# A change to a kernel

A Trainium2 kernel in raw Bass. Each change is traced through the code before it is run; then its result is given, and at the end why.

## The inputs

From the reference program:

~~~python
D_MODEL = 1024
BATCH = 1
SEQ = 512
DEPTH = 2
CHUNK = 64
Q_BLOCK = 128
HEAD_DIM = 64
N_GROUP_HEADS = 4
GROUP_WIDTH = N_GROUP_HEADS * HEAD_DIM
N_GROUPS = 4
D_MIX = N_GROUPS * GROUP_WIDTH
ROPE_THETA = 500000.0
RET_THETA = 10000.0
KV_RANK = 128
IDX_HEADS = 8
IDX_DIM = 64
TOPK_MAX = 256
DIFF_HALF = HEAD_DIM // 2
EPS = 1e-6
IN_SIZES = (
    GROUP_WIDTH, KV_RANK, IDX_HEADS * IDX_DIM, IDX_DIM, IDX_HEADS, GROUP_WIDTH,
    GROUP_WIDTH, GROUP_WIDTH, GROUP_WIDTH, GROUP_WIDTH,
    GROUP_WIDTH, GROUP_WIDTH, GROUP_WIDTH, GROUP_WIDTH,
    GROUP_WIDTH, GROUP_WIDTH, GROUP_WIDTH, GROUP_WIDTH,
)
D_IN = 14 * GROUP_WIDTH + KV_RANK + IDX_HEADS * IDX_DIM + IDX_DIM + IDX_HEADS
kernel_name = 'hybrid_head_group_streaming_encoder'
_drawn_inputs = setup_inputs
def setup_inputs(seed: int = 0) -> dict:
    key = jax.random.key(seed)
    ks = jax.random.split(key, 20)
    f32 = jnp.float32
    def nrm(k, shape, scale):
        return jax.random.normal(k, shape, f32) * scale
    def gain(k, shape):
        return 1.0 + 0.02 * jax.random.normal(k, shape, f32)
    x = jax.random.normal(ks[0], (BATCH, SEQ, D_MODEL), f32)
    offs = jax.random.randint(ks[1], (BATCH, 1), 0, 4096, dtype=jnp.int32)
    positions = (jnp.arange(SEQ, dtype=jnp.int32)[None, :] + offs).astype(jnp.int32)
    return {
        'x': x,
        'positions': positions,
        'norm_g': gain(ks[2], (DEPTH, D_MODEL)),
        'w_in': nrm(ks[3], (DEPTH, D_MODEL, D_IN), D_MODEL ** -0.5),
        'kv_norm_g': gain(ks[4], (DEPTH, KV_RANK)),
        'w_kv_up': nrm(ks[5], (DEPTH, KV_RANK, 2 * HEAD_DIM), KV_RANK ** -0.5),
        'q_norm_a': gain(ks[6], (DEPTH, HEAD_DIM)),
        'k_norm_a': gain(ks[7], (DEPTH, HEAD_DIM)),
        'ret_norm_g': gain(ks[8], (DEPTH, GROUP_WIDTH)),
        'q_norm_c': gain(ks[9], (DEPTH, DIFF_HALF)),
        'k_norm_c': gain(ks[10], (DEPTH, DIFF_HALF)),
        'lam_q1': nrm(ks[11], (DEPTH, DIFF_HALF), 0.1),
        'lam_k1': nrm(ks[12], (DEPTH, DIFF_HALF), 0.1),
        'lam_q2': nrm(ks[13], (DEPTH, DIFF_HALF), 0.1),
        'lam_k2': nrm(ks[14], (DEPTH, DIFF_HALF), 0.1),
        'subln_g': gain(ks[15], (DEPTH, HEAD_DIM)),
        'w_out': nrm(ks[16], (DEPTH, D_MIX, D_MODEL), D_MIX ** -0.5),
    }
def setup_inputs(seed=0):
    import zlib
    import numpy as np
    out = dict(_drawn_inputs(seed))
    spreads = {}
    factors = {'kv_norm_g': 8.0,
     'q_norm_a': 8.0,
     'k_norm_a': 8.0,
     'ret_norm_g': 6.845,
     'q_norm_c': 8.0,
     'k_norm_c': 7.89,
     'lam_k1': 2.752,
     'lam_q2': 4.357,
     'lam_k2': 6.69,
     'subln_g': 8.0}
    for name, (base, spread) in spreads.items():
        noise = np.random.default_rng([zlib.crc32(name.encode()), seed]).standard_normal(out[name].shape)
        drawn = base * np.exp(spread * noise) if base else spread * noise
        out[name] = __import__('jax').numpy.asarray(drawn.astype(out[name].dtype))
    for name, factor in factors.items():
        out[name] = (out[name] * factor).astype(out[name].dtype)
    return out
~~~

## The kernel

This version passes the check below. Parts that the changes do not touch are left out, as marked.

~~~python
import math
from contextlib import ExitStack
import numpy as np
import concourse.bass as bass
from concourse import mybir
SEQ, D_MODEL, DEPTH, CHUNK, P = 512, 1024, 2, 64, 128
HEAD, HEADS, WIDTH = 64, 4, 256
KV_RANK, IDX_HEADS, DIFF_HALF, TOPK = 128, 8, 32, 128
EPS = 1e-6
TILES = SEQ // P
KT = D_MODEL // P
ROPE_THETA, RET_THETA = 500000.0, 10000.0
F_A, F_C, F_B = 8, 4, 32
ROT_A, ROT_C, ROT_B = slice(0, 8), slice(8, 12), slice(12, 44)
FREQS = F_A + F_C + F_B
GROUPS = [
    ("A0", [(0, 256), (896, 960)]),
    ("A1", [(256, 384), (960, 968)]),
    ("A2", [(384, 896)]),
    ("C0", [(2248, 2760)]),
    ("C1", [(2760, 3272)]),
    ("D0", [(3272, 3784)]),
    ("D1", [(3784, 4296)]),
    ("A3", [(968, 1224)]),
    ("B0", [(1224, 1736)]),
    ("B1", [(1736, 2248)]),
    ("O0", 512),
    ("O1", 512),
]
NAMES = [n for n, _ in GROUPS]
COLS = [c if isinstance(c, int) else sum(b - a for a, b in c) for _, c in GROUPS]
OFFSETS = [KT * sum(COLS[:g]) for g in range(len(GROUPS) + 1)]
SLICES = [(g, k) for g in range(len(GROUPS)) for k in range(KT)]
RAW = 3
SPLIT = 3
PAIRS = len(SLICES) // 2
PER_SLOT = PAIRS // RAW
VECS = {}
# ... lines 39 to 43 left out
N_VEC = VECS["one_minus"][1]
CONSTS = {}
# ... lines 46 to 49 left out
N_CONST = CONSTS["freq"][1]
RSQ = {}
# ... lines 52 to 54 left out
MASKED = -1e30
INVALID = -3.0e38
TAKEN = -3.4e38
SLOT = ("slot",)
WORK_AT = {1: 0, 2: 256, 3: 640}
D_AT = {0: 0, 1: 512, 2: 896, 3: 1152}
def schedule():
    s = []
    sliced = [0]
    def slices(n):
        for i in range(sliced[0], sliced[0] + n):
            s.append(("slice", i))
            if i + 2 < len(SLICES):
                s.append(("split", i + 2))
        sliced[0] += n
    def group_end(name):
        return (NAMES.index(name) + 1) * KT - sliced[0]
    def weave(steps, name):
        n, slots, done, at = group_end(name), steps.count(SLOT), 0, 0
        for step in steps:
            if step == SLOT:
                at += 1
                while done * slots < n * at:
                    slices(1)
                    done += 1
            else:
                s.append(step)
    s += [("xT", 0, 0), ("split", 0), ("xT", 0, 1), ("xT", 0, 2), ("split", 1), ("xT", 0, 3), ("xT", 1, 0), ("xT", 1, 1)]
    slices(1)
    s += [("xT", 1, 2)]
    slices(1)
    s += [("xT", 1, 3), ("h_stats",)]
    slices(2)
    s += [("rsq", "h"), ("h_rs",), ("lam",)]
    slices(2)
    s += [("rs_row",)]
    slices(10)
    s += [("a_sq",)]
    slices(1)
    s += [("rsq", "a")]
# ... lines 95 to 117 left out
    def take(n):
        n = max(n, 0)
        out, top[:] = top[:n], top[n:]
        return out
    units = [("C", t, hp) for t in range(TILES) for hp in range(2)]
    att = [("att_s", *units[0]), ("att_e", *units[0]), SLOT] + take(2) + [SLOT, ("att_c", *units[0])]
    for i, u in enumerate(units):
        if i + 1 < len(units):
            att += [("att_s", *units[i + 1])]
        att += [("att_t", *u, 0), ("att_t", *u, 2)]
        if i + 1 < len(units):
            att += [("att_e", *units[i + 1])]
        if i == 1:
            att += [("gate", "C")]
        if i == 2:
            att += [("gated", "C")]
        if i == 6:
            att += [("gate", "D")]
        att += take(2) + [SLOT, ("att_v", *u, 0), ("att_v", *u, 2)] + take(2) + [SLOT]
        if i + 1 < len(units):
            att += [("att_c", *units[i + 1])]
    weave(att, "A3")
    d = []
    for h in range(HEADS):
        a = ("A", h, 0)
        d += take(len(top) - 16 * (3 - h))
        d += [("att_s", *a), ("dz", h, 3), ("dz", h, 2)] + take(1)
        if h == 0:
            d += [("gate", "A"), ("gated", "D")]
        d += [SLOT] + take(1)
        if h:
            d += [("dpv", h - 1)]
        d += [("att_e", *a)] + take(1)
        if h > 1:
            d += [("b_rope", 2 * (h - 2))]
        d += [SLOT, ("da", h, 3), ("da", h, 2), ("dz", h, 1), ("dz", h, 0), ("att_t", *a, 0), ("att_t", *a, 1)]
        if h == 0:
            d += [("gated", "A"), ("y_sq",)]
        d += take(1)
        d += [SLOT] + ([("rsq", "y")] if h == 0 else [("c_post",)] if h == 1 else []) + [("att_c", *a)]
        d += [("att_v", *a, 0), ("att_t", *a, 2), ("att_v", *a, 1), ("att_t", *a, 3), SLOT, ("da", h, 1), ("da", h, 0)]
        d += [("att_v", *a, 2), ("att_v", *a, 3)]
        if h > 1:
            d += [("b_rope", 2 * (h - 2) + 1)]
    cut = [i for i, x in enumerate(d) if x == ("b_rope", 0)][0]
    weave(d[:cut], "B0")
# ... lines 164 to 179 left out
SCHEDULE = schedule()
FREE_BANKS = (4, 5, 6, 7)
OUT_ORDER = ("C", "D", "A", "B")
MAPS = {"A": (0, 1, 2, 3), "C": (0, 2)}
# ... lines 184 to 206 left out
    for step in SCHEDULE:
        if step[0] == "da":
            order.append(kept.pop(("dz", *step[1:])))
        for key in fills_of(step):
# ... lines 211 to 221 left out
TURN = turns()
UNITS = [s[1:] for s in SCHEDULE if s[0] == "att_s"]
PT_AT = {s[1:]: n for n, s in enumerate([s for s in SCHEDULE if s[0] == "att_t"])}
PV_AT = {s[1:]: n for n, s in enumerate([s for s in SCHEDULE if s[0] == "att_v"])}
assert list(PT_AT) == list(PV_AT)
GATES = [s[1] for s in SCHEDULE if s[0] == "gate"]
IDX = [s for s in SCHEDULE if s[0] == "idx"]
DZ = {s[1:]: n for n, s in enumerate([s for s in SCHEDULE if s[0] == "dz"])}
DA = {s[1:]: n for n, s in enumerate([s for s in SCHEDULE if s[0] == "da"])}
RSQ_AT = {s[1]: n for n, s in enumerate([s for s in SCHEDULE if s[0] == "rsq"])}
Y_AT = {"A": 0, "B": 256, "C": 512, "D": 768}
V_AT = {"C": 0, "D": 1, "B": 2}
SPLITS = [s[1] for s in SCHEDULE if s[0] == "split"]
assert SPLITS == list(range(len(SLICES)))
def encoder(nc, x, pos, w, norm_g, vecs, w_kv, consts, out):
    f32, f32r, i32 = mybir.dt.float32, mybir.dt.float32r, mybir.dt.int32
    ACT, ALU, AX = mybir.ActivationFunctionType, mybir.AluOpType, mybir.AxisListType.X
    ctx = ExitStack()
    with ctx:
        def sb(name, *shape, dt=f32):
            return ctx.enter_context(nc.sbuf_tensor(name, [P, *shape], dt))
        def sem(name):
            return ctx.enter_context(nc.semaphore(name))
        X = sb("X", TILES, D_MODEL)
        hT = [sb(f"hT_{part}", KT, SEQ, dt=f32r) for part in ("hi", "lo")]
        WR = sb("WR", RAW, 2 * 512)
        WS = [sb(f"WS_{part}", SPLIT, 512, dt=f32r) for part in ("hi", "lo")]
        AH = sb("AH", TILES, 15, HEAD)
        CW = sb("CW", TILES, KV_RANK + IDX_HEADS)
        VA = sb("VA", TILES, HEAD)
        AT = sb("AT", 8, SEQ)
        QK = sb("QK", TILES, 512)
        QKT = sb("QKT", 4, SEQ)
        V = sb("V", 3, TILES, WIDTH)
        G = sb("G", TILES, D_MODEL)
        L = sb("L", 2, 4, SEQ)
        PT = sb("PT", 2, TILES, P)
        DL = sb("DL", 2, 1280)
        WORK = sb("WORK", 1152)
        T = sb("T", 2, SEQ)
        GE = sb("GE", TILES, WIDTH)
        C = sb("C", N_CONST)
        VEC = sb("VEC", N_VEC)
        NG = sb("NG", KT)
        WKV = sb("WKV", 2 * HEAD)
        COS = sb("COS", TILES, FREQS)
        SIN = sb("SIN", TILES, FREQS)
        SS = sb("SS", 128)
        VAR = sb("VAR", 128)
        RS = sb("RS", 128)
        NEWT = sb("NEWT", 128)
        M8 = sb("M8", 8)
        MX = sb("MX", 2, 4)
        NM = sb("NM", 2, 4)
        SUM = sb("SUM", 2, 4)
        RINV = sb("RINV", 2, 4)
        RHO = sb("RHO", 2, 2)
        LAM = sb("LAM", 8)
        SG = sb("SG", HEAD)
        MU = sb("MU", 16)
        YT = sb("YT", WIDTH)
        DT = AT[:, 4:8, :]
        DAT = AH[:, :, :, :].rearrange("p t h d -> p (t h d)")[:, 0:2560].rearrange("p (b n) -> p b n", b=2)
        YC = AH[:, :, :, :].rearrange("p t h d -> p (t h d)")[:, 2560:3584].rearrange("p (t n) -> p t n", t=TILES)
        SQ = L[:, :, :, :].rearrange("p a b n -> p (a b n)")[:, 2048:4096]
        SQY = T[:, :, :].rearrange("p a n -> p (a n)").rearrange("p (t n) -> p t n", t=TILES)
        H32 = PT
        CKT = PT[:, 0, :, :]
        R = DL[:, :, 0:SEQ]
        RSB = DL[:, 0, 768:1280]
        SD = DL[:, :, 0:SEQ].rearrange("p b (h q) -> p b h q", h=HEADS)
        KS = T[:, :, :].rearrange("p a n -> p (a n)").rearrange("p (t h d) -> p t h d", t=TILES, h=HEADS)
        STATE = QK[:, :, :].rearrange("p t n -> p (t n)")[:, 1024:1792].rearrange("p (t s n) -> p t s n", t=3, s=2)
        YB = QK[:, :, :].rearrange("p t n -> p (t n)")[:, 0:1024].rearrange("p (t n) -> p t n", t=TILES)
        early = SQ
        ANG, TURNS_ = (early[:, a:a + TILES * FREQS].rearrange("p (t f) -> p t f", t=TILES) for a in (0, 256))
        POS = early[:, 512:516]
        POS_I = early[:, 516:520].bitcast(i32)
        PS = [ctx.enter_context(nc.psum_tensor(f"PS{b}", [P, 512], f32)) for b in range(8)]
        def const(name):
            a, b = CONSTS[name]
            return C[:, a:b]
        def vec(name):
            a, b = VECS[name]
            return VEC[:, a:b]
        IDENT = const("ident")
        x_in = [sem(f"x_in{t}") for t in range(TILES)]
        const_in = sem("const_in")
        setup_dve = sem("setup_dve")
        setup_act = sem("setup_act")
        tables_ready = sem("tables_ready")
        weights_in = [sem(f"weights_in{i}") for i in range(RAW)]
        raw_free = sem("raw_free")
        layer_done = sem("layer_done")
        layer_cleared = sem("layer_cleared")
# ... lines 317 to 320 left out
        vecs_in = sem("vecs_in")
# ... lines 322 to 324 left out
        h_hi_ready = sem("h_hi_ready")
# ... lines 326 to 332 left out
        var_ready = sem("var_ready")
# ... lines 334 to 338 left out
        c_roped = sem("c_roped")
# ... lines 340 to 347 left out
        gate_clamped = sem("gate_clamped")
        sigmoid_ready = sem("sigmoid_ready")
        gate_ready = sem("gate_ready")
# ... lines 351 to 362 left out
        def tok(t, n=1):
            return slice(t * P, (t + n) * P)
        def wait_filled(e, key):
            b, _, f = TURN[key]
            e.wait_ge(bank_filled[b], f)
            return PS[b]
        def wait_copied(e, key):
            b, n, _ = TURN[key]
            e.wait_ge(bank_drained[b], n + 1)
        def drains(ins, key):
            ins.then_inc(bank_drained[TURN[key][0]], 1)
        def wait_projected(e, name):
            for t in range(TILES):
                wait_copied(e, ("proj", name, t))
        def wait_h_split(e, j, t):
            e.wait_ge((h_lo_dve, h_lo_pool)[t % 2], 2 * j + t // 2 + 1)
        def wait_slice_used(e, i):
            g, k = SLICES[i]
            if k == KT - 1:
                wait_filled(e, ("proj", NAMES[g], TILES - 1))
            else:
                e.wait_ge(slice_used, i - g + 1)
        def raw(i):
            n = COLS[SLICES[i][0]]
            return WR[:, i // 2 % RAW, (i % 2) * n:(i % 2 + 1) * n]
        def chain(e, s):
            count = [0]
            def note(ins):
                count[0] += 1
                ins.then_inc(s, 1)
            def settle():
                if count[0]:
                    e.wait_ge(s, count[0])
            def link(ins):
                note(ins)
                settle()
            return link, note, settle
        def head_view(a, b):
            return AH[:, :, a:b, :]
        def map_operands(kind, t, hp, m):
            n = (t + 1) * P
            if kind == "C":
                rows = slice(32 * m, 32 * m + 32)
                return QKT[rows, hp, tok(t)], QKT[rows, 2 + hp, 0:n], n
            base = 64 * (m % 2)
            rows = slice(base, base + 64)
            return AT[rows, m // 2, tok(t)], AT[rows, 3 if base == 0 else 2, 0:n], n
        def probs_counts(u):
            return 4 * (UNITS.index(u) + 1)
        C_UNITS = [u for u in UNITS if u[0] == "C"]
        SETUP = 11
        block = ctx.enter_context(nc.Block())
        @block.sync
        def _(sp):
            sp.dma_start(C[:, :], consts).then_inc(const_in, 16)
            sp.dma_start(POS_I[:, :], pos).then_inc(const_in, 16)
            for t in range(TILES):
                sp.dma_start(X[:, t, :], x[tok(t), :]).then_inc(x_in[t], 16)
            sp.sem_inc(raw_free, RAW)
            with sp.Fori(0, DEPTH) as l:
                for j in range(PAIRS):
                    g, k = SLICES[2 * j]
                    n = COLS[g]
                    sp.wait_ge(raw_free, l * PAIRS + (j + 1))
                    sp.dma_start(WR[:, j % RAW, 0:2 * n],
                                 w[l][:, OFFSETS[g] + k * n:OFFSETS[g] + (k + 2) * n]).then_inc(weights_in[j % RAW], 16)
            sp.wait_ge(layer_done, 4 * DEPTH)
            for t in range(TILES):
                sp.dma_start(out[tok(t), :], X[:, t, :]).then_inc(stored, 16)
            sp.wait_ge(stored, 16 * TILES)
        @block.tensor
        def _(pe):
            def bank(key):
                b, n, _ = TURN[key]
                if n:
                    pe.wait_ge(bank_drained[b], n)
                return PS[b]
            def filled(ins, key):
                ins.then_inc(bank_filled[TURN[key][0]], 1)
            pe.wait_ge(const_in, 32)
            with pe.Fori(0, DEPTH) as l:
                for step in SCHEDULE:
# ... lines 445 to 490 left out
                        filled(ins, step)
                    elif kind == "kv_up":
                        wait_copied(pe, ("ckvT",))
                        pe.wait_ge(vecs_in, 48)
                        ps = bank(step)
                        for t in range(TILES):
                            ins = pe.matmul(ps[:, tok(t)], CKT[:, t, :], WKV[:, :], start=True, stop=True)
# ... lines 498 to 647 left out
        def _(act):
            act.wait_ge(setup_dve, SETUP)
            nc.scalar.activation(SIN[:, :, :], ANG[:, :, :], ACT.Sin).then_inc(tables_ready, 1)
            nc.scalar.activation(COS[:, :, :], TURNS_[:, :, :], ACT.Sin).then_inc(tables_ready, 1)
            act.preload_act_table_set("natural_log_exp_and_others")
            with act.Fori(0, DEPTH) as l:
                link, note, settle = chain(act, act_step)
                act.dma_start(NG[:, :], norm_g[l].rearrange("(p k) -> p k", k=KT)).then_inc(vecs_in, 16)
                act.dma_start(VEC[:, :], vecs[l].partition_broadcast(P)).then_inc(vecs_in, 16)
                act.dma_start(WKV[:, :], w_kv[l]).then_inc(vecs_in, 16)
                def scaled(dst, src, t):
                    return nc.scalar.activation(dst, src, ACT.Copy, scale=RS[:, t:t + 1])
                def copy_out(key, dst, src, scale=1.0):
                    drains(nc.scalar.activation(dst, src, ACT.Copy, scale=scale), key)
                for step in SCHEDULE:
# ... lines 663 to 676 left out
                    elif kind == "split":
                        i = step[1]
                        g, k = SLICES[i]
                        if i % 2 == 0:
                            act.wait_ge(weights_in[i // 2 % RAW], (l * PER_SLOT + (i // 2 // RAW + 1)) * 16)
                        if i >= SPLIT:
                            wait_slice_used(act, i - SPLIT)
                        nc.scalar.activation(WS[0][:, i % SPLIT, 0:COLS[g]], raw(i), ACT.Copy).then_inc(w_hi_ready, 1)
                    elif kind == "xT":
                        _, j, t = step
                        wait_copied(act, step)
                        nc.scalar.activation(hT[0][:, 4 * j:4 * j + 4, tok(t)], H32[:, t % 2, :, :], ACT.Copy) \
                            .then_inc(h_hi_ready, 1)
                    elif kind == "slice" and SLICES[step[1]][1] == KT - 1:
                        name = NAMES[SLICES[step[1]][0]]
# ... lines 692 to 697 left out
                        for t in range(TILES):
                            key = ("proj", name, t)
                            ps = wait_filled(act, key)
                            if name == "A0":
                                drains(scaled(AH[:, t, 0:5, :].rearrange("p h d -> p (h d)"), ps[:, 0:320], t), key)
                            elif name == "A1":
                                drains(scaled(CW[:, t, :], ps[:, 0:136], t), key)
                            elif name == "A2":
                                drains(scaled(AH[:, t, 7:15, :].rearrange("p h d -> p (h d)"), ps[:, :], t), key)
                            elif name in ("C0", "B0"):
# ... lines 708 to 713 left out
                                drains(scaled(G[:, t, y:y + 256], ps[:, 256:512], t), key)
                    elif kind == "a_sq":
                        wait_projected(act, "A0")
                        wait_projected(act, "A1")
                        note(nc.scalar.activation(SQ[:, 0:1280].rearrange("p (t h d) -> p t h d", t=TILES, h=5),
                                                  head_view(0, 5), ACT.Square))
                        nc.scalar.activation(SQ[:, 1280:1792].rearrange("p (t n) -> p t n", t=TILES),
                                             CW[:, :, 0:KV_RANK], ACT.Square).then_inc(squares, 1)
                    elif kind == "ckvT":
                        wait_h_split(act, 1, 2)
# ... lines 724 to 774 left out
                    elif kind == "gate":
                        y = Y_AT[step[1]]
                        i = GATES.index(step[1])
                        act.wait_ge(gate_clamped, i + 1)
                        link(nc.scalar.activation(GE[:, :, :], GE[:, :, :], ACT.Exp, scale=-1.0))
                        link(nc.scalar.activation(GE[:, :, :], GE[:, :, :], ACT.Ln, bias=1.0))
                        nc.scalar.activation(GE[:, :, :], GE[:, :, :], ACT.Exp, scale=-1.0).then_inc(sigmoid_ready, 1)
                    elif kind == "y_sq":
                        for u in C_UNITS:
                            wait_copied(act, ("att_o", *u))
                        nc.scalar.activation(SQY[:, :, :], YC[:, :, :], ACT.Square).then_inc(squares, 1)
                    elif kind == "b_sq":
                        act.wait_ge(centred, TILES)
                        nc.scalar.activation(SQY[:, :, :], YB[:, :, :], ACT.Square).then_inc(squares, 1)
# ... lines 789 to 806 left out
                    elif kind == "yT":
                        if step[1] == OUT_ORDER[0]:
                            wait_filled(act, ("proj", "B1", TILES - 1))
                        for j in range(2):
                            ps = wait_filled(act, (*step, j))
                            nc.scalar.activation(hT[0][:, 2 * OUT_ORDER.index(step[1]) + j, :], ps[:, :], ACT.Copy) \
                                .then_inc(h_hi_ready, 1)
                act.drain().then_inc(layer_done, 1)
                act.wait_ge(layer_cleared, l + 1)
        @block.vector
        def _(dve):
            v = nc.vector
            link, note, settle = chain(dve, setup_dve)
# ... lines 820 to 838 left out
            with dve.Fori(0, DEPTH) as l:
                link, note, settle = chain(dve, dve_step)
                def reduce_groups(use, src, lo, hi, n):
                    a = RSQ[use][0]
                    link(v.tensor_reduce(SS[:, a + lo:a + hi], src, op=ALU.add, axis=AX))
                    return v.tensor_scalar(VAR[:, a + lo:a + hi], SS[:, a + lo:a + hi], 1.0 / n, EPS, ALU.mult, ALU.add)
                def newton(use, done=None):
                    a, b = RSQ[use]
                    dve.wait_ge(rsq_guess, RSQ_AT[use] + 1)
                    link(v.tensor_tensor(NEWT[:, a:b], RS[:, a:b], RS[:, a:b], ALU.mult))
                    link(v.tensor_tensor(NEWT[:, a:b], NEWT[:, a:b], VAR[:, a:b], ALU.mult))
                    link(v.tensor_scalar(NEWT[:, a:b], NEWT[:, a:b], -0.5, 1.5, ALU.mult, ALU.add))
                    last = v.tensor_tensor(RS[:, a:b], RS[:, a:b], NEWT[:, a:b], ALU.mult)
                    last.then_inc(done, 1) if done is not None else link(last)
                def rs(use, lo=0, hi=None):
                    a, b = RSQ[use]
                    return RS[:, a + lo:(b if hi is None else a + hi)]
# ... lines 856 to 859 left out
                    def scratch(i):
                        return T[:, i, 0:n].rearrange("p (t h f) -> p t h f", t=rows, h=heads)
# ... lines 862 to 870 left out
                for step in SCHEDULE:
                    kind = step[0]
                    if kind == "h_stats":
# ... lines 874 to 879 left out
                        v.tensor_scalar(VAR[:, 0:4], SS[:, 0:4], 1.0 / D_MODEL, EPS, ALU.mult, ALU.add) \
                            .then_inc(var_ready, 1)
                    elif kind == "h_rs":
                        newton("h", h_rs_ready)
                    elif kind == "rs_row":
                        ps = wait_filled(dve, step)
                        drains(v.tensor_copy(RSB[:, :], ps[:, :]), step)
                    elif kind == "lam":
                        dve.wait_ge(vecs_in, 48)
                        for i in range(2):
                            v.tensor_tensor_reduce(out=YT[:, 32 * i:32 * i + 32], in0=vec(f"lam_q{i + 1}"),
                                                   in1=vec(f"lam_k{i + 1}"), scale=1.0, scalar=0.0, op0=ALU.mult,
                                                   op1=ALU.add, accum_out=LAM[:, i:i + 1]).then_inc(lam_sums, 1)
                        note(v.tensor_scalar(SG[:, :], vec("subln_g"), vec("one_minus"), None, ALU.mult))
                    elif kind == "xT":
                        _, j, t = step
                        dve.wait_ge(vecs_in, 48)
                        ps = wait_filled(dve, step)
                        if j or t >= 2:
                            wait_h_split(dve, *((j, t - 2) if t >= 2 else (0, t + 2)))
                        drains(v.tensor_tensor(H32[:, t % 2, :, :], ps[:, :].rearrange("p (s n) -> p s n", s=4),
                                               NG[:, 4 * j:4 * j + 4].unsqueeze(2).broadcast_to([P, 4, P]),
                                               ALU.mult), step)
                        if t % 2 == 0:
                            dve.wait_ge(h_hi_ready, TILES * j + t + 1)
                            v.tensor_tensor(hT[1][:, 4 * j:4 * j + 4, tok(t)], H32[:, 0, :, :],
                                            hT[0][:, 4 * j:4 * j + 4, tok(t)].bitcast(f32), ALU.subtract) \
                                .then_inc(h_lo_dve, 1)
                    elif kind == "a_sq":
                        dve.wait_ge(squares, 3)
                        note(reduce_groups("a", SQ[:, 0:1280].rearrange("p (g d) -> p g d", d=HEAD), 0, 20, HEAD))
                        reduce_groups("a", SQ[:, 1280:1792].rearrange("p (g d) -> p g d", d=KV_RANK), 20, 24,
                                      KV_RANK).then_inc(var_ready, 1)
                    elif kind == "a_norm":
                        newton("a")
# ... lines 915 to 939 left out
                    elif kind == "a_rope":
                        dve.wait_ge(a_roped, 1)
                        rope(AH[:, :, 0:6, 0:8], AH[:, :, 0:6, 8:16], ROT_A, 6, (a_roped, 1))
                        dve.wait_ge(a_roped, 2)
                        v.tensor_copy(AH[:, :, 6, :], AH[:, :, 4, :]).then_inc(a_roped, 1)
                    elif kind == "c_rope":
                        tiles = slice(2 * step[1], 2 * step[1] + 2)
                        q = QK[:, tiles, :].rearrange("p t (g d) -> p t g d", d=DIFF_HALF)
                        dve.wait_ge(*((c_roped, 1) if step[1] else (a_roped, 2)))
                        rope(q[:, :, :, 0:4], q[:, :, :, 4:8], ROT_C, 16, (c_roped, 1), tiles)
                    elif kind == "b_rope":
                        i, tiles = step[1] // 2, slice(2 * (step[1] % 2), 2 * (step[1] % 2) + 2)
                        if step[1] == 0:
                            wait_projected(dve, "B0")
                            dve.wait_ge(c_roped, 2)
                        else:
                            dve.wait_ge(b_roped, step[1])
                        q = QK[:, tiles, 256 * i:256 * i + 256].rearrange("p t (h d) -> p t h d", d=HEAD)
                        rope(q[:, :, :, 0:32], q[:, :, :, 32:64], ROT_B, HEADS, (b_roped, 1), tiles)
                    elif kind == "ks":
                        dve.wait_ge(b_roped, 4)
                        for t in range(TILES):
                            ins = v.tensor_tensor(KS[:, t, :, :], QK[:, t, 256:512].rearrange("p (h d) -> p h d", d=HEAD),
                                                  const("k_decay").unsqueeze(2).broadcast_to([P, HEADS, HEAD]), ALU.mult)
                            (note(ins) if t < TILES - 1 else ins.then_inc(ks_ready, 1))
                    elif kind == "c_sq":
                        dve.wait_ge(squares, 5)
# ... lines 967 to 1046 left out
                    elif kind == "att_v" and step[-1] == MAPS[step[1]][-1]:
# ... lines 1048 to 1058 left out
                        else:
# ... lines 1060 to 1063 left out
                            wait_copied(dve, out_key)
                            dve.wait_ge(gate_ready, GATES.index("A") + 1)
                            v.tensor_tensor(G[:, t, 0:256], G[:, t, 0:256], YT[:, :], ALU.mult).then_inc(ya_ready, 1)
                    elif kind == "gate":
                        y = Y_AT[step[1]]
                        i = GATES.index(step[1])
                        wait_projected(dve, {"A": "A3", "B": "B1", "C": "C1", "D": "D1"}[step[1]])
                        if i:
                            dve.wait_ge(gate_ready, i)
                        v.tensor_scalar(GE[:, :, :], G[:, :, y:y + 256], -44.0, None, ALU.max).then_inc(gate_clamped, 1)
                    elif kind == "y_sq":
                        dve.wait_ge(squares, 6)
                        reduce_groups("y", SQY[:, :, :].rearrange("p t n -> p (t n)").rearrange("p (g d) -> p g d", d=HEAD), 0, 16, HEAD) \
                            .then_inc(var_ready, 1)
                    elif kind == "c_post":
                        newton("y")
# ... lines 1080 to 1187 left out
        def _(pool):
            p = nc.gpsimd
            with pool.Fori(0, DEPTH) as l:
                link, note, settle = chain(pool, pool_step)
                for step in SCHEDULE:
                    kind = step[0]
                    if kind == "split":
                        i = step[1]
                        n = COLS[SLICES[i][0]]
                        pool.wait_ge(w_hi_ready, i + 1)
                        p.tensor_tensor(WS[1][:, i % SPLIT, 0:n], raw(i), WS[0][:, i % SPLIT, 0:n].bitcast(f32),
                                        ALU.subtract).then_inc(w_lo_ready, 1)
                    elif kind == "xT":
                        _, j, t = step
                        if t % 2:
                            pool.wait_ge(h_hi_ready, TILES * j + t + 1)
                            p.tensor_tensor(hT[1][:, 4 * j:4 * j + 4, tok(t)], H32[:, 1, :, :],
                                            hT[0][:, 4 * j:4 * j + 4, tok(t)].bitcast(f32), ALU.subtract) \
                                .then_inc(h_lo_pool, 1)
                    elif kind == "gated":
                        y = Y_AT[step[1]]
                        pool.wait_ge(sigmoid_ready, GATES.index(step[1]) + 1)
                        p.tensor_tensor(G[:, :, y:y + 256], G[:, :, y:y + 256], GE[:, :, :], ALU.mult) \
                            .then_inc(gate_ready, 1)
                    elif step == ("bkv", 0):
                        wait_filled(pool, ("BT", TILES - 1))
                        pool.wait_ge(ks_ready, 1)
                        p.memset(STATE[:, :, :, :], 0.0).then_inc(states_zeroed, 1)
                    elif kind == "c_post":
                        y = Y_AT["C"]
                        pool.wait_ge(yc_normed, 1)
                        pool.wait_ge(gate_ready, GATES.index("C") + 1)
                        p.tensor_tensor(G[:, :, y:y + 256], G[:, :, y:y + 256], YC[:, :, :], ALU.mult) \
                            .then_inc(yc_ready, 1)
                    elif kind == "gains":
                        y = Y_AT["B"]
                        pool.wait_ge(gate_ready, GATES.index("B") + 1)
                        p.tensor_tensor(G[:, :, y:y + 256], G[:, :, y:y + 256],
                                        vec("ret_norm_g").unsqueeze(1).broadcast_to([P, TILES, WIDTH]), ALU.mult) \
                            .then_inc(gains_ready, 1)
                    elif kind == "dz":
                        _, h, j = step
                        pool.wait_ge(softplus_ready, DZ[(h, j)] + 1)
                        d = DL[:, h % 2, D_AT[j]:D_AT[j] + P]
                        p.affine_select(out=d, in_=d, compare_op=ALU.is_gt, fill=0.0, base=0, pattern=[[1, P]],
                                        channel_multiplier=-1).then_inc(softplus_masked, 1)
                    elif kind == "da":
                        _, h, j = step
                        wait_copied(pool, ("dz", h, j))
                        d = DAT[:, h % 2, D_AT[j]:D_AT[j] + P]
                        p.affine_select(out=d, in_=d, compare_op=ALU.is_gt, fill=0.0, base=0, pattern=[[1, P]],
                                        channel_multiplier=-1).then_inc(d_masked, 1)
                pool.drain().then_inc(layer_done, 1)
                pool.wait_ge(layer_done, l * 4 + 4)
                pool.sem_inc(layer_over, 1)
                pool.sem_clear(in_layer)
                pool.sem_inc(layer_cleared, 1)
def constants():
    i = np.arange(P, dtype=np.float64)
    c = np.zeros((P, N_CONST), np.float64)
    def put(name, a):
        lo, hi = CONSTS[name]
        c[:, lo:hi] = np.asarray(a).reshape(P, hi - lo)
    log_gamma = np.log1p(-(2.0 ** (-5.0 - np.arange(HEADS))))
    put("ident", np.eye(P))
    seen = ~((i[None, :] < CHUNK) & (i[:, None] >= CHUNK))
    dist = np.abs(i[:, None] - i[None, :]) - (i[None, :] + 1)
    put("decay", np.stack([np.exp(g * dist) * seen * HEAD ** -0.5 for g in log_gamma], 1))
    put("tri", np.where(i[:, None] >= i[None, :], -1.0, 0.0))
    put("neg_ones", np.full((P, P), -1.0))
    bias = np.zeros((P, SEQ))
    bias[:CHUNK, SEQ - CHUNK:] = MASKED
    put("chunk_bias", bias)
    put("k_decay", np.exp(log_gamma[None, :] * (P - 1 - i)[:, None]) * HEAD ** -0.5)
    put("q_decay", np.exp(log_gamma[None, :] * (i + 1)[:, None]))
    put("state_decay", np.exp(log_gamma * P).reshape(2, 2)[:, (i >= 64).astype(int)].T)
    freq = []
    for theta, half, rot in ((ROPE_THETA, F_A, 16), (ROPE_THETA, F_C, 8), (RET_THETA, F_B, 64)):
        freq.append(np.float32(theta) ** (-np.arange(half, dtype=np.float32) * np.float32(2.0) / np.float32(rot)))
    put("freq", np.tile(np.concatenate(freq), (P, 1)))
    return c.astype(np.float32)
def kernel(**inputs):
# ... lines 1270 to 1284 left out
    arrays = {
        "x": np.ascontiguousarray(a["x"][0]),
        "pos": np.ascontiguousarray(a["positions"].reshape(TILES, P).T),
        "w": np.ascontiguousarray(np.concatenate(parts, axis=2)),
        "norm_g": np.ascontiguousarray(a["norm_g"]),
        "vecs": np.ascontiguousarray(np.concatenate([rows.get(n, a.get(n)) for n in VECS], axis=1)),
        "w_kv": np.ascontiguousarray(a["w_kv_up"]),
        "consts": constants(),
    }
    nc = bacc.Bacc("TRN2", target_bir_lowering=False, num_devices=1)
    args = [nc.dram_tensor(f"in_{n}", v.shape, mybir.dt.from_np(v.dtype), kind="ExternalInput").ap()
            for n, v in arrays.items()]
    out = nc.dram_tensor("out", (SEQ, D_MODEL), mybir.dt.float32, kind="ExternalOutput").ap()
# ... lines 1298 to 1301 left out
~~~

## The check

Each version is built for the chip and then run in the instruction-level simulator with its race detector on. The run must end, and the outputs must be finite and agree with the reference within bounds. A version can fail by a data race, a semaphore race, a deadlock, NaN or inf, wrong values, a read of memory that it has not written, or a refusal by the build. The simulator fills memory that was never written with NaN and refuses most reads of bytes that still belong to an earlier tile. The race detector takes semaphore waits and drains, with what follows from them, as order. Queue order serves between TensorE's matmuls and transposes, except in the row-tile case below; on another engine it does not order a compute instruction's write after an earlier compute instruction's read, whatever the distance. It also counts as data races, when nothing orders them, two engines on one PSUM bank and 32-partition quadrant, reads included; two matmuls from different row tiles of one tiling mode into one bank and quadrant; and two Pool instructions in which different Q7 cores both read or both write the same 16 partitions, the cores being counted from each operand's start partition. A wait on an engine's compute instruction covers its earlier compute instructions. Most reads of SBUF or PSUM bytes last written under another tensor's name are refused, padding included.

## Change 1, to the kernel above

~~~diff
--- before.py
+++ after.py
@@ -14,14 +14,13 @@
 ROT_A, ROT_C, ROT_B = slice(0, 8), slice(8, 12), slice(12, 44)
 FREQS = F_A + F_C + F_B
 GROUPS = [
-    ("A0", [(0, 256), (896, 960)]),
-    ("A1", [(256, 384), (960, 968)]),
+    ("A0", [(0, 256), (896, 960), (256, 384), (960, 968)]),
     ("A2", [(384, 896)]),
     ("C0", [(2248, 2760)]),
     ("C1", [(2760, 3272)]),
     ("D0", [(3272, 3784)]),
+    ("A3", [(968, 1224)]),
     ("D1", [(3784, 4296)]),
-    ("A3", [(968, 1224)]),
     ("B0", [(1224, 1736)]),
     ("B1", [(1736, 2248)]),
     ("O0", 512),
@@ -31,7 +30,7 @@
 COLS = [c if isinstance(c, int) else sum(b - a for a, b in c) for _, c in GROUPS]
 OFFSETS = [KT * sum(COLS[:g]) for g in range(len(GROUPS) + 1)]
 SLICES = [(g, k) for g in range(len(GROUPS)) for k in range(KT)]
-RAW = 3
+RAW = 4
 SPLIT = 3
 PAIRS = len(SLICES) // 2
 PER_SLOT = PAIRS // RAW
@@ -83,12 +82,14 @@
     slices(1)
     s += [("xT", 1, 2)]
     slices(1)
-    s += [("xT", 1, 3), ("h_stats",)]
+    s += [("xT", 1, 3)]
     slices(2)
+    s += [("h_stats",)]
+    slices(1)
     s += [("rsq", "h"), ("h_rs",), ("lam",)]
     slices(2)
     s += [("rs_row",)]
-    slices(10)
+    slices(1)
     s += [("a_sq",)]
     slices(1)
     s += [("rsq", "a")]
@@ -127,24 +128,22 @@
         att += [("att_t", *u, 0), ("att_t", *u, 2)]
         if i + 1 < len(units):
             att += [("att_e", *units[i + 1])]
-        if i == 1:
-            att += [("gate", "C")]
-        if i == 2:
-            att += [("gated", "C")]
-        if i == 6:
-            att += [("gate", "D")]
         att += take(2) + [SLOT, ("att_v", *u, 0), ("att_v", *u, 2)] + take(2) + [SLOT]
+        if i in (1, 5):
+            att += [("gate", "C" if i == 1 else "A")]
+        if i in (2, 6):
+            att += [("gated", "C" if i == 2 else "A")]
         if i + 1 < len(units):
             att += [("att_c", *units[i + 1])]
-    weave(att, "A3")
+    weave(att, "D1")
     d = []
     for h in range(HEADS):
         a = ("A", h, 0)
         d += take(len(top) - 16 * (3 - h))
         d += [("att_s", *a), ("dz", h, 3), ("dz", h, 2)] + take(1)
-        if h == 0:
-            d += [("gate", "A"), ("gated", "D")]
         d += [SLOT] + take(1)
+        if h == 1:
+            d += [("gated", "D")]
         if h:
             d += [("dpv", h - 1)]
         d += [("att_e", *a)] + take(1)
@@ -152,11 +151,13 @@
             d += [("b_rope", 2 * (h - 2))]
         d += [SLOT, ("da", h, 3), ("da", h, 2), ("dz", h, 1), ("dz", h, 0), ("att_t", *a, 0), ("att_t", *a, 1)]
         if h == 0:
-            d += [("gated", "A"), ("y_sq",)]
+            d += [("y_sq",)]
         d += take(1)
         d += [SLOT] + ([("rsq", "y")] if h == 0 else [("c_post",)] if h == 1 else []) + [("att_c", *a)]
         d += [("att_v", *a, 0), ("att_t", *a, 2), ("att_v", *a, 1), ("att_t", *a, 3), SLOT, ("da", h, 1), ("da", h, 0)]
         d += [("att_v", *a, 2), ("att_v", *a, 3)]
+        if h == 0:
+            d += [("gate", "D")]
         if h > 1:
             d += [("b_rope", 2 * (h - 2) + 1)]
     cut = [i for i, x in enumerate(d) if x == ("b_rope", 0)][0]
@@ -259,7 +260,6 @@
         DL = sb("DL", 2, 1280)
         WORK = sb("WORK", 1152)
         T = sb("T", 2, SEQ)
-        GE = sb("GE", TILES, WIDTH)
         C = sb("C", N_CONST)
         VEC = sb("VEC", N_VEC)
         NG = sb("NG", KT)
@@ -290,6 +290,8 @@
         R = DL[:, :, 0:SEQ]
         RSB = DL[:, 0, 768:1280]
         SD = DL[:, :, 0:SEQ].rearrange("p b (h q) -> p b h q", h=HEADS)
+        GE = {g: (L[:, 0, :, :] if g == "B" else T[:, :, :]).rearrange("p a n -> p (a n)")[:, 0:1024]
+              .rearrange("p (t n) -> p t n", t=TILES) for g in "ABCD"}
         KS = T[:, :, :].rearrange("p a n -> p (a n)").rearrange("p (t h d) -> p t h d", t=TILES, h=HEADS)
         STATE = QK[:, :, :].rearrange("p t n -> p (t n)")[:, 1024:1792].rearrange("p (t s n) -> p t s n", t=3, s=2)
         YB = QK[:, :, :].rearrange("p t n -> p (t n)")[:, 0:1024].rearrange("p (t n) -> p t n", t=TILES)
@@ -310,6 +312,7 @@
         setup_dve = sem("setup_dve")
         setup_act = sem("setup_act")
         tables_ready = sem("tables_ready")
+        norm_in = sem("norm_in")
         weights_in = [sem(f"weights_in{i}") for i in range(RAW)]
         raw_free = sem("raw_free")
         layer_done = sem("layer_done")
@@ -491,7 +494,7 @@
                         filled(ins, step)
                     elif kind == "kv_up":
                         wait_copied(pe, ("ckvT",))
-                        pe.wait_ge(vecs_in, 48)
+                        pe.wait_ge(vecs_in, 32)
                         ps = bank(step)
                         for t in range(TILES):
                             ins = pe.matmul(ps[:, tok(t)], CKT[:, t, :], WKV[:, :], start=True, stop=True)
@@ -649,10 +652,10 @@
             act.wait_ge(setup_dve, SETUP)
             nc.scalar.activation(SIN[:, :, :], ANG[:, :, :], ACT.Sin).then_inc(tables_ready, 1)
             nc.scalar.activation(COS[:, :, :], TURNS_[:, :, :], ACT.Sin).then_inc(tables_ready, 1)
+            act.dma_start(NG[:, :], norm_g[0].rearrange("(p k) -> p k", k=KT)).then_inc(norm_in, 16)
             act.preload_act_table_set("natural_log_exp_and_others")
             with act.Fori(0, DEPTH) as l:
                 link, note, settle = chain(act, act_step)
-                act.dma_start(NG[:, :], norm_g[l].rearrange("(p k) -> p k", k=KT)).then_inc(vecs_in, 16)
                 act.dma_start(VEC[:, :], vecs[l].partition_broadcast(P)).then_inc(vecs_in, 16)
                 act.dma_start(WKV[:, :], w_kv[l]).then_inc(vecs_in, 16)
                 def scaled(dst, src, t):
@@ -685,6 +688,8 @@
                     elif kind == "xT":
                         _, j, t = step
                         wait_copied(act, step)
+                        if step == ("xT", 1, TILES - 1):
+                            act.dma_start(NG[:, :], norm_g[l + 1].rearrange("(p k) -> p k", k=KT)).then_inc(norm_in, 16)
                         nc.scalar.activation(hT[0][:, 4 * j:4 * j + 4, tok(t)], H32[:, t % 2, :, :], ACT.Copy) \
                             .then_inc(h_hi_ready, 1)
                     elif kind == "slice" and SLICES[step[1]][1] == KT - 1:
@@ -699,9 +704,8 @@
                             key = ("proj", name, t)
                             ps = wait_filled(act, key)
                             if name == "A0":
-                                drains(scaled(AH[:, t, 0:5, :].rearrange("p h d -> p (h d)"), ps[:, 0:320], t), key)
-                            elif name == "A1":
-                                drains(scaled(CW[:, t, :], ps[:, 0:136], t), key)
+                                note(scaled(AH[:, t, 0:5, :].rearrange("p h d -> p (h d)"), ps[:, 0:320], t))
+                                drains(scaled(CW[:, t, :], ps[:, 320:456], t), key)
                             elif name == "A2":
                                 drains(scaled(AH[:, t, 7:15, :].rearrange("p h d -> p (h d)"), ps[:, :], t), key)
                             elif name in ("C0", "B0"):
@@ -714,7 +718,7 @@
                                 drains(scaled(G[:, t, y:y + 256], ps[:, 256:512], t), key)
                     elif kind == "a_sq":
                         wait_projected(act, "A0")
-                        wait_projected(act, "A1")
+                        settle()
                         note(nc.scalar.activation(SQ[:, 0:1280].rearrange("p (t h d) -> p t h d", t=TILES, h=5),
                                                   head_view(0, 5), ACT.Square))
                         nc.scalar.activation(SQ[:, 1280:1792].rearrange("p (t n) -> p t n", t=TILES),
@@ -776,12 +780,14 @@
                         y = Y_AT[step[1]]
                         i = GATES.index(step[1])
                         act.wait_ge(gate_clamped, i + 1)
-                        link(nc.scalar.activation(GE[:, :, :], GE[:, :, :], ACT.Exp, scale=-1.0))
-                        link(nc.scalar.activation(GE[:, :, :], GE[:, :, :], ACT.Ln, bias=1.0))
-                        nc.scalar.activation(GE[:, :, :], GE[:, :, :], ACT.Exp, scale=-1.0).then_inc(sigmoid_ready, 1)
+                        ge = GE[step[1]]
+                        link(nc.scalar.activation(ge, ge, ACT.Exp, scale=-1.0))
+                        link(nc.scalar.activation(ge, ge, ACT.Ln, bias=1.0))
+                        nc.scalar.activation(ge, ge, ACT.Exp, scale=-1.0).then_inc(sigmoid_ready, 1)
                     elif kind == "y_sq":
                         for u in C_UNITS:
                             wait_copied(act, ("att_o", *u))
+                        act.wait_ge(gate_ready, GATES.index("A") + 1)
                         nc.scalar.activation(SQY[:, :, :], YC[:, :, :], ACT.Square).then_inc(squares, 1)
                     elif kind == "b_sq":
                         act.wait_ge(centred, TILES)
@@ -885,7 +891,7 @@
                         ps = wait_filled(dve, step)
                         drains(v.tensor_copy(RSB[:, :], ps[:, :]), step)
                     elif kind == "lam":
-                        dve.wait_ge(vecs_in, 48)
+                        dve.wait_ge(vecs_in, 32)
                         for i in range(2):
                             v.tensor_tensor_reduce(out=YT[:, 32 * i:32 * i + 32], in0=vec(f"lam_q{i + 1}"),
                                                    in1=vec(f"lam_k{i + 1}"), scale=1.0, scalar=0.0, op0=ALU.mult,
@@ -893,17 +899,17 @@
                         note(v.tensor_scalar(SG[:, :], vec("subln_g"), vec("one_minus"), None, ALU.mult))
                     elif kind == "xT":
                         _, j, t = step
-                        dve.wait_ge(vecs_in, 48)
+                        dve.wait_ge(norm_in, l * 16 + 16)
                         ps = wait_filled(dve, step)
                         if j or t >= 2:
                             wait_h_split(dve, *((j, t - 2) if t >= 2 else (0, t + 2)))
                         drains(v.tensor_tensor(H32[:, t % 2, :, :], ps[:, :].rearrange("p (s n) -> p s n", s=4),
                                                NG[:, 4 * j:4 * j + 4].unsqueeze(2).broadcast_to([P, 4, P]),
                                                ALU.mult), step)
-                        if t % 2 == 0:
-                            dve.wait_ge(h_hi_ready, TILES * j + t + 1)
-                            v.tensor_tensor(hT[1][:, 4 * j:4 * j + 4, tok(t)], H32[:, 0, :, :],
-                                            hT[0][:, 4 * j:4 * j + 4, tok(t)].bitcast(f32), ALU.subtract) \
+                        if t % 2:
+                            dve.wait_ge(h_hi_ready, TILES * j + t)
+                            v.tensor_tensor(hT[1][:, 4 * j:4 * j + 4, tok(t - 1)], H32[:, 0, :, :],
+                                            hT[0][:, 4 * j:4 * j + 4, tok(t - 1)].bitcast(f32), ALU.subtract) \
                                 .then_inc(h_lo_dve, 1)
                     elif kind == "a_sq":
                         dve.wait_ge(squares, 3)
@@ -951,7 +957,7 @@
                         i, tiles = step[1] // 2, slice(2 * (step[1] % 2), 2 * (step[1] % 2) + 2)
                         if step[1] == 0:
                             wait_projected(dve, "B0")
-                            dve.wait_ge(c_roped, 2)
+                            dve.wait_ge(gate_ready, GATES.index("D") + 1)
                         else:
                             dve.wait_ge(b_roped, step[1])
                         q = QK[:, tiles, 256 * i:256 * i + 256].rearrange("p t (h d) -> p t h d", d=HEAD)
@@ -1070,7 +1076,14 @@
                         wait_projected(dve, {"A": "A3", "B": "B1", "C": "C1", "D": "D1"}[step[1]])
                         if i:
                             dve.wait_ge(gate_ready, i)
-                        v.tensor_scalar(GE[:, :, :], G[:, :, y:y + 256], -44.0, None, ALU.max).then_inc(gate_clamped, 1)
+                        if step[1] == "C":
+                            dve.wait_ge(c_roped, 2)
+                        elif step[1] == "D":
+                            dve.wait_ge(var_ready, RSQ_AT["y"] + 1)
+                        elif step[1] == "B":
+                            for m in (2, 3):
+                                wait_filled(dve, ("att_t", "A", TILES - 1, 0, m))
+                        v.tensor_scalar(GE[step[1]], G[:, :, y:y + 256], -44.0, None, ALU.max).then_inc(gate_clamped, 1)
                     elif kind == "y_sq":
                         dve.wait_ge(squares, 6)
                         reduce_groups("y", SQY[:, :, :].rearrange("p t n -> p (t n)").rearrange("p (g d) -> p g d", d=HEAD), 0, 16, HEAD) \
@@ -1207,7 +1220,7 @@
                     elif kind == "gated":
                         y = Y_AT[step[1]]
                         pool.wait_ge(sigmoid_ready, GATES.index(step[1]) + 1)
-                        p.tensor_tensor(G[:, :, y:y + 256], G[:, :, y:y + 256], GE[:, :, :], ALU.mult) \
+                        p.tensor_tensor(G[:, :, y:y + 256], G[:, :, y:y + 256], GE[step[1]], ALU.mult) \
                             .then_inc(gate_ready, 1)
                     elif step == ("bkv", 0):
                         wait_filled(pool, ("BT", TILES - 1))
@@ -1286,7 +1299,7 @@
         "x": np.ascontiguousarray(a["x"][0]),
         "pos": np.ascontiguousarray(a["positions"].reshape(TILES, P).T),
         "w": np.ascontiguousarray(np.concatenate(parts, axis=2)),
-        "norm_g": np.ascontiguousarray(a["norm_g"]),
+        "norm_g": np.concatenate([a["norm_g"], a["norm_g"][:1]]),
         "vecs": np.ascontiguousarray(np.concatenate([rows.get(n, a.get(n)) for n in VECS], axis=1)),
         "w_kv": np.ascontiguousarray(a["w_kv_up"]),
         "consts": constants(),
~~~

### Trace

1. Hunks in order.
   - GROUPS: A1 merged into A0 (456 columns), A3 moved before D1. RAW goes 3→4.
   - schedule(): `h_stats` two slices later, `slices(10)`→`slices(1)`, gates C/A/D and their `gated` moved, the att weave ends at "D1".
   - GE tensor removed. GE becomes views of T (C, A, D) and of L[:,0] (B).
   - New semaphore `norm_in`. NG is loaded before the loop and at xT(1,3). `vecs_in` waits go 48→32.
   - A0 evacuation in two activations; `settle()` in a_sq.
   - Gate code uses GE[g]; new waits in y_sq, b_rope and gate.
   - DVE lo split moved to odd t.
   - Host `norm_g` gets a third row.

2. Slices and rings. There are 11 groups × 8 = 88 slices, PAIRS = 44, PER_SLOT = 11, and 44 = 4·11, so slot `j % RAW` restarts at 0 in each layer. The split wait `(l * PER_SLOT + (i // 2 // RAW + 1)) * 16` gives 16 for i=0, 176 for i=86 (43//4+1=11), and 192 for l=1, i=0. SP waits `raw_free` ≥ l·44+j+1 with RAW=4 preloaded, so each slot has one load in flight. Raw width is 2·456=912 ≤ 1024; WS takes 456 ≤ 512; a PSUM row of 456 fp32 fits one bank. WR grows 4 KiB and GE's 4 KiB goes, so the space is unchanged.

3. Slice counts before a_sq: 1+1+2+1+2+1 = 8, which is A0's end. So a_sq follows A0's evacuation in Activation order. The step `rs_row` and `rsq h` still precede slice 7.

4. A0 evacuation. Columns 0:320 go to AH and 320:456 to CW (128 KV + 8 index), matching the new range list. The first read of the bank carries `note`, the second `drains`; a wait on the second covers the first, so PE refills late enough. In a_sq, `wait_projected(act, "A0")` and `settle()` order both writes before the Squares. Any remaining use of the name "A1" in unprinted lines cannot be judged.

5. NG. Does the reload race with readers? The last DVE reader is xT(1,3); the DMA is issued after `wait_copied(act, step)` for that very instruction, which covers the earlier seven. Layer 1 readers wait `norm_in` ≥ 32, and layer 0 readers wait 16 before the second DMA can start. Row l+1 = 2 exists, since the host concatenates a third row and `args` uses `v.shape`. The final load is read by nobody. `norm_in` counts across layers, so it must not be in `in_layer`; it is declared beside `weights_in` and `raw_free`, which also count across layers. The definition of `in_layer` is left out.

6. `vecs_in` now counts two DMAs, 32. DVE used to wait for it at xT; now `lam` does, before any gain use that is printed. kv_up waits itself. Pool's `gains` comes after gate_ready, which follows DVE's gate and so `lam`. VEC reload waits for `layer_cleared`. This closes in the printed lines.

7. The lo split on DVE. At t=1, j=0: H32[:,1] is written, then `wait_ge(h_hi_ready, 4j+t)` = 1, which is Activation's copy of t=0, itself after DVE's write of H32[:,0]. So the RAW on H32[:,0] is ordered through Activation. At t=2 the write of H32[:,0] waits `h_lo_dve` ≥ 1 from step t=1, which follows the h_hi read. At j=1,t=0 the wait is (0,2): `h_lo_dve` ≥ 2, given at xT(0,3). For odd t, `h_lo_pool` guards H32[:,1]. Could DVE hang at xT(0,3)? It needs h_hi ≥ 3, from Activation's xT(0,2), earlier in its list. Slice 0 comes after xT(1,1), so all of j=0 is split by then. At xT(1,3) h_hi ≥ 7, from xT(1,2), also earlier. No cycle appears.

8. Gate order: GATES = C, A, D, B; `gated` order is C, A, D, then B in unprinted lines. Indices give gate_ready 1, 2, 3 in Pool order. Does A3 finish before gate A? The att list has 2+16=18 SLOTs for 16 slices (A3, D1) if the earlier weave ends at D0. After unit 5's SLOTs at=14, and 16·14=224 needs 13 slices, so A3's 8 are done. With the old gate D at i=6 needing D1, this reading is consistent. D1 finishes by SLOT 18, before gate D at the end of h=0. An Activation gate never precedes the drain it depends on.

9. T as GE["C"]. Previous T users are the ropes: `dve.wait_ge(c_roped, 2)` covers c_rope's scratch reads, and a_rope precedes through a_roped. Where c_rope(1) stands in the list is in left-out lines; gate C at unit 1 needs it earlier.

10. T as GE["A"]: DVE waits gate_ready ≥ 1, so Pool has read C's sigmoid, and Activation's writes precede it through sigmoid_ready. Then y_sq writes SQY=T: `act.wait_ge(gate_ready, GATES.index("A") + 1)` = 2, Pool's read of T for A. `gated A` at i=6 precedes y_sq in Pool's list, so no hang.

11. T as GE["D"]: DVE read SQY in its y reduction; `var_ready ≥ RSQ_AT["y"] + 1` is raised by the last instruction of that reduction, after a `link` on the reduce. Pool's A read is covered by gate_ready ≥ 2. Then b_rope(0) at h=2 writes T scratch after gate_ready ≥ 3. The removed c_roped wait is carried by gate C earlier in DVE order. KS and b_sq keep their b_roped and centred waits.

12. Cycle around gate D? `gated D` at h=1 comes after two dz of h=1 on Pool; gate D on DVE and Activation closes h=0. dpv(0) follows `gated D`. Activation at gate D waits for DVE, which must pass att_v(A,0,3), where it waits `wait_copied(dve, out_key)`; the drain is in left-out lines, and the same shape must hold for y_sq. No printed wait closes a loop.

13. GE["B"] = L[p,0,0:2,:], 1024 floats. The last readers of L in attention are PE transposes of unit A,3; `wait_filled` on m=2 and 3 covers the earlier PE reads too, and DVE/Activation work on L feeds those transposes. SQ is L[1], disjoint. Later L users in the layer are not printed. Shapes [P,4,256] agree, SBUF fp32 is legal on DVE, Activation and Pool, and DVE writes every byte before Activation reads it.

14. Weighing. No printed line shows a fault. The riskiest access is gate D's write of T over SQY, closed by `dve.wait_ge(var_ready, RSQ_AT["y"] + 1)`, with gate B's write of L next, closed by `wait_filled` on the last transposes. What remains is unseen use of T or L, which would be a data race. The forecast is a pass.

Verdict before the run: it passes the check (chance of passing: 77 in 100).

### Result

The version failed with a semaphore race.

~~~text
SemaphoreRace: The program ends on core 0 but no engine of the core is ordered after these semaphore increments. Wait for each on core 0 before the program ends (a plain Pool drain also waits for Pool's own DMAs):
  semaphore $108 norm_in: Activation (I-2616) (incremented it to 48)
~~~

## Trying a fix

The message says that the program ends with no engine ordered after the increment that Activation's DMA I-2616 gives `norm_in`, raising it to 48. The load before the loop gives 16. The added `act.dma_start(NG[:, :], norm_g[l + 1]...)` at `("xT", 1, TILES - 1)` gives 32 in layer 0 and 48 in layer 1. DVE waits for `l * 16 + 16`, so 16 and then 32. The third load has no reader, and `act.drain()` is no wait on its semaphore. Step 5 noted that nobody reads it but drew no fault from that. The repair has to supply a wait for 16 * (DEPTH + 1) = 48 before the program ends. SP's closing lines run once, beside the wait for `stored`, so the wait there holds up no layer and leaves the prefetch whole.

~~~diff
--- before.py
+++ after.py
@@ -433,4 +433,5 @@
             for t in range(TILES):
                 sp.dma_start(out[tok(t), :], X[:, t, :]).then_inc(stored, 16)
+            sp.wait_ge(norm_in, 16 * (DEPTH + 1))
             sp.wait_ge(stored, 16 * TILES)
         @block.tensor
~~~

SP now ends only after all three loads have landed: 16 + 2 * 16 = 48, which is exactly what it waits for. The message's value of 48 shows that nothing clears `norm_in` between layers, so the count is reachable and no deadlock arises. No other increment is named in the message. The remaining risk is wrong values or a fault in left-out lines that this end-of-program report hid; it weighs little, since the run reached its end. Chance of passing: 90 in 100.

The patched version passed the check.

The run confirms that SP's wait for all three loads closes the report; the patched version was not run on a chip. The patch cures the fault: the program now really ends after the last `NG` load. It adds one wait and gives up no part of the change and no overlap between layers. Activation's end, after its loop, would serve as well. The load of the padding row stays, though nothing reads it.

## Why change 1 failed

The rule comes from the message: some engine must be ordered after every DMA's semaphore increment before the program ends, whether or not anything reads the loaded bytes. Before the change the `NG` load raised `vecs_in`, and DVE waited for its full count in each layer, before the first use.

On a chip the values are not at risk, since nobody reads that row. Harm from an unawaited load is unlikely: SP later waits for `layer_done` and its stores.

The trace in hindsight. Step 5 went wrong. It found the deciding fact, "The final load is read by nobody", and took that as harmless, asking only about data races on `NG`, the bounds of `norm_g[l + 1]` and whether `norm_in` is among the semaphores of `in_layer`. It named the waits for 16 and 32, which cover the first two loads, and did not ask which wait covers the third. The printed code shows the contrast: SP ends with `sp.wait_ge(stored, 16 * TILES)`, though nothing on the core reads `out`.

Step 8 leaned on the earlier weave ending at D0; in the left-out lines it ends at C1. Its conclusion holds: 24·14/18 gives 19 slices, and D0 and A3 take 16, so A3 is done. Step 12 says "the same shape must hold for y_sq", which closes nothing. Step 14's "No printed line shows a fault" falls with step 5; its fear of T or L reuse did not show in the run of the patched version.

To carry over. When a load is turned into a prefetch of the next layer in raw Bass, list each increment of its semaphore beside the wait that covers it, the last trip included: a final prefetch that nobody reads still needs a wait, or for Pool's own DMAs a plain Pool drain, before the program ends.
